# A change to a kernel

A Trainium2 kernel in Tile. Each change is traced through the code before it is run; then its result is given, and at the end why.

## The inputs

From the reference program:

~~~python
D_MODEL = 2048
BATCH = 1
SEQ = 256
DEPTH = 1
DEC_BATCH = 8
DEC_SEQ = 8
PAST_LEN = 2048
PAGE_SIZE = 128
GLA_HEADS = 4
GLA_DK = D_MODEL // 2 // GLA_HEADS
GLA_DV = D_MODEL // GLA_HEADS
GLA_GATE_RANK = 16
GLA_GATE_TAU = 16.0
GLA_CHUNK = 64
SSD_INNER = 2 * D_MODEL
SSD_HEAD_DIM = 64
SSD_HEADS = SSD_INNER // SSD_HEAD_DIM
SSD_GROUPS = 8
SSD_HPG = SSD_HEADS // SSD_GROUPS
SSD_STATE = 128
SSD_CONV = 4
SSD_CONV_DIM = SSD_INNER + 2 * SSD_GROUPS * SSD_STATE
SSD_CHUNK = 64
D_FF = ((8 * D_MODEL // 3 + 255) // 256) * 256
N_ADA = 6
EPS = 1e-6
SPLIT_SIZES = (GLA_HEADS * GLA_DK, GLA_HEADS * GLA_DK, GLA_HEADS * GLA_DV, GLA_HEADS * GLA_DV,
               GLA_GATE_RANK, SSD_INNER, SSD_CONV_DIM, SSD_HEADS, 2 * D_MODEL)
N_IN = sum(SPLIT_SIZES)
kernel_name = "hybrid_gla_ssd_adaln_decoder_step"
_first_inputs = setup_inputs
_narrow_inputs = setup_inputs
~~~

The reference program's inputs, by name, type and shape:

~~~text
x_prompt: float32 [1, 256, 2048]
x_sample: float32 [8, 8, 2048]
c_prompt: float32 [1, 2048]
c_sample: float32 [8, 2048]
state_gla: float32 [1, 8, 4, 256, 512]
state_ssm: float32 [1, 8, 64, 64, 128]
state_conv: float32 [1, 8, 3, 6144]
w_ada: float32 [1, 2048, 12288]
b_ada: float32 [1, 12288]
w_in: float32 [1, 2048, 20560]
w_gla_gate: float32 [1, 16, 1024]
b_gla_gate: float32 [1, 1024]
gla_norm: float32 [1, 512]
w_gla_proj: float32 [1, 2048, 2048]
conv_w: float32 [1, 4, 6144]
conv_b: float32 [1, 6144]
dt_bias: float32 [1, 64]
A_log: float32 [1, 64]
d_skip: float32 [1, 64]
ssd_norm: float32 [1, 4096]
w_ssd_proj: float32 [1, 4096, 2048]
w_mix_out: float32 [1, 2048, 2048]
w_ffn_in: float32 [1, 2048, 11264]
w_ffn_out: float32 [1, 5632, 2048]
final_norm: float32 [2048]
~~~

## The kernel

This version passes the check below. Parts that the changes do not touch are left out, as marked.

~~~python
from contextlib import ExitStack
import numpy as np
import concourse.bass as bass
import concourse.bacc as bacc
import concourse.tile as tile
from concourse import mybir
from concourse.bass_utils import run_bass_kernel_spmd
F32 = mybir.dt.float32
F32R = mybir.dt.float32r
I32 = mybir.dt.int32
AF = mybir.ActivationFunctionType
ALU = mybir.AluOpType
PSUM = bass.MemoryType.PSUM
DRAM = bass.MemoryType.DRAM
D = 2048
NT = 320
NP = 256
NS = 64
KT = 16
EPS = 1e-6
GH = 4
NG = 8
FFC = (8, 8, 6)
ADA_ORDER = [1, 5, 2, 6, 3, 7] + list(range(8, 24))
NQ = 21
N_S = 10
N_ST = 10
N_N = 5
GATE_Q = 1
FLUSH = 2
SPARE = (8, 16)
AHEAD0 = 4
AHEAD = 4
NORM_SLOTS = (2, 5)
S_AHEAD = 2
GLA_ORDER = ("i5", "i7", "p0", "i6", "i8", "p1", "i10", "i9", "p2", "i11")
C_MASK = 0
C_SEL = 448
C_ROW = 512
C_N = 516
E_ONES = 0
E_IDENT = 128
E_BA = 256
E_N = 352
V_GN = 0
V_SN = 4
V_FN = 36
V_DS = 52
V_CB = 84
V_CW = 132
V_N = 324
def hybrid_kernel(tc, ctx, a, o):
    nc = tc.nc
    V, S, G = nc.vector, nc.scalar, nc.gpsimd
    const = ctx.enter_context(tc.tile_pool(name="const", bufs=1))
    stage = ctx.enter_context(tc.tile_pool(name="stage", bufs=2))
    pool = ctx.enter_context(tc.tile_pool(name="pool", bufs=1))
    psum = ctx.enter_context(tc.tile_pool(name="psum", bufs=1, space=PSUM))
    dram = ctx.enter_context(tc.tile_pool(name="dram", bufs=1, space=DRAM))
    ctx.enter_context(tc.manual_schedule(engines={mybir.EngineType.PE}))
    def qtile(dt=F32, name="q"):
        t = pool.tile([128, 4, NT], dt, tag="q", bufs=NQ, name=name)
        return t
    def stile(shape, dt=F32, name="s"):
        t = pool.tile(shape, dt, tag="s", bufs=N_S, name=name)
        return t
    def ntile(shape, dt=F32, name="n"):
        t = pool.tile(shape, dt, tag="n", bufs=N_N, name=name)
        return t
    def mm_ps():
        t = psum.tile([128, 512], F32, tag="mm", bufs=4, name="mm")
        return t
    def ax_ps(name="ax"):
        t = psum.tile([128, 512], F32, tag="ax", bufs=3, name=name)
        return t
    erl = const.tile([128, E_N], F32)
    cst = const.tile([128, C_N], F32)
    vec = const.tile([128, V_N], F32)
# ... lines 79 to 82 left out
    eps_t = const.tile([128, 1], F32)
    one_t = const.tile([128, 1], F32)
    mod = const.tile([128, 96, 9], F32)
    V.memset(eps_t, EPS)
    V.memset(one_t, 1.0)
    def tt(eng, out, in0, in1, op):
        return eng.tensor_tensor(out=out, in0=in0, in1=in1, op=op)
    def act(out, in_, func, **kw):
        return S.activation(out=out, in_=in_, func=func, **kw)
    class Tensor:
        last = None
        def matmul(self, *args, **kw):
            Tensor.last = nc.tensor.matmul(*args, **kw)
        def transpose(self, *args, **kw):
            Tensor.last = nc.tensor.transpose(*args, **kw)
    T = Tensor()
    def now(x):
        if Tensor.last is not None:
            after(x, Tensor.last)
        return x
    def after(x, y):
        tc.add_manual_dep(x.ins, y.ins.name, mybir.DependencyInfo(mybir.DependencyClass.NoSync, mybir.DependencyReason.DATA),
                          reason="take the buffer no earlier than its data")
    def split(hi, lo, src, eng=V):
        first = S.copy(hi, src)
        return first, tt(eng, lo, src, hi.bitcast(F32), ALU.subtract)
    class Background:
        def __init__(self):
            self.queue = []
            self.wait = 0
        def add(self, gen):
            self.queue.append(gen)
        def tick(self):
            if self.wait > 0:
                self.wait -= 1
                return
            if self.queue:
                try:
                    self.wait = next(self.queue[0]) or 0
                except StopIteration:
                    self.queue.pop(0)
        def drain(self):
            while self.queue:
                self.wait = 0
                self.tick()
    bg = Background()
    def load_raw(src, spare=False):
        if spare:
            raw = pool.tile([128, 1024], F32, tag="q", bufs=NQ, name="araw")
        else:
            raw = stage.tile([128, 1024], F32, tag="raw", bufs=4, name="raw")
        load = nc.sync.dma_start(raw, src)
        if spare:
            now(load)
        return raw
    def split_w(raw):
        whi = stage.tile([128, 1024], F32R, tag="whi", bufs=3, name="whi")
        wlo = stage.tile([128, 1024], F32R, tag="wlo", bufs=3, name="wlo")
        return (whi, wlo), split(whi, wlo, raw)
    class Stream:
        def __init__(self, plan):
            self.plan = plan
            self.raws = []
            self.parts = []
            self.used = 0
            self.hold = []
        def fetch(self, n):
            while len(self.raws) < min(self.used + n, len(self.plan)):
                name, i, q, h = self.plan[len(self.raws)]
                self.raws.append(load_raw(a[name][i, q, :, h * 1024:(h + 1) * 1024]))
        def ahead(self, n):
            self.fetch(n)
            while len(self.parts) < min(self.used + n, len(self.plan)):
                i = len(self.parts)
                part, ops = split_w(self.raws[i])
                self.parts.append(part)
                hold = self.hold.pop(0) if self.hold else None
                for x, y in zip(ops, hold or ()):
                    after(x, y)
        def take(self, name):
            assert self.plan[self.used] == name, (self.plan[self.used], name)
            self.ahead(1)
            self.used += 1
            return self.parts[self.used - 1]
    STAGES = ((0, (0,)), (0, (1,)), (1, (0, 1)), (2, (0, 1)), (3, (0, 1)))
    COLS = (1, 2, 4, 3, 0)
    def win(i):
        return [("w_in", i, q) for q in range(4)]
    def plan():
        p = []
        for w in GLA_ORDER:
            p += win(int(w[1:])) if w[0] == "i" else [("w_gp", int(w[1:]), n) for n in range(4)]
        for g in range(NG):
            base = 12 + 5 * (g // 2)
# ... lines 177 to 179 left out
            p += win(base + 2 + 2 * (g % 2))
            p += [("w_gp", 3, n) for n in range(4)] if g == 0 else [("w_sp", g - 1, n) for n in range(4)]
        for c in range(4):
            p += win(32 + c)
# ... lines 184 to 195 left out
    c_s = const.tile([128, KT, 32], F32)
# ... lines 197 to 200 left out
    class Ada:
        def __init__(self):
            self.units = []
            for h in range(2):
                for c in (0, 4):
                    self.units += [(a["w_adf"][c // 4, h, u], c, 2 * h, 2, u) for u in range(2)]
            for j, c in enumerate(ADA_ORDER):
                self.units += [(a["w_ada"][j, q], c, 0, 4, q) for q in range(4)]
            self.loaded = []
            self.parts = []
            self.ps = None
            self.hold = None
        def load(self, small=False, spare=False):
            if self.units:
                src, c, b0, nb, q = self.units.pop(0)
                if small:
                    raws = []
                    for h in range(4):
                        raw = stile([128, 512], name="araw")
                        now(nc.sync.dma_start(raw, src[:, h * 512:(h + 1) * 512]))
                        raws.append(raw)
                else:
                    raws = [load_raw(src[:, h * 1024:(h + 1) * 1024], spare or c < 8) for h in range(2)]
                self.loaded.append((c, b0, nb, q, raws))
        def preload(self):
            if len(self.units) > 4 and not self.loaded:
                self.load()
        def mm(self):
            self.flush()
            self.unit()
        def unit(self):
            if not self.loaded:
                return
            c, b0, nb, q, raws = self.loaded.pop(0)
            if q == 0:
                t = psum.tile([128, 512], F32, tag="ad", bufs=1, name="ad")
                self.ps = t
            w = 128 * nb
            m = 2048 // w
            n = m // len(raws)
            for j in range(m):
                T.matmul(self.ps[32 * (j % 4):32 * (j % 4) + 32, :w], c_s[:, m * q + j, :],
                         raws[j // n][:, (j % n) * w:(j % n) * w + w], start=q == 0 and j < 4,
                         stop=q == nb - 1 and j >= m - 4, tile_position=(0, 32 * (j % 4)))
            if q == nb - 1:
                part = stile([128, 512], name="adap")
                S.copy(part[:, :w], self.ps[:, :w])
                self.parts.append((c, b0, nb, part))
        def flush(self):
            while self.parts:
                c, b0, nb, part = self.parts.pop(0)
                p2 = ax_ps("p2")
                for i in range(nb):
                    T.transpose(p2[:, 128 * i:128 * i + 128], part[:, i * 128:(i + 1) * 128], ident)
                blk = 4 * c + b0
                dst = mod[:, blk:blk + nb, :]
                bias = erl[:, E_BA + blk:E_BA + blk + nb].unsqueeze(2).to_broadcast([128, nb, 9])
                src = pool.tile([128, nb, 9], F32, tag="ada", bufs=1, name="strips")
                V.tensor_reduce(out=src, in_=p2[:, 0:128 * nb].rearrange("p (a j m) -> p a m j", j=4, m=32)[:, :, 0:9],
                                axis=mybir.AxisListType.X, op=ALU.add)
                if c // 4 in (1, 4):
                    x = V.scalar_tensor_tensor(out=dst, in0=src, scalar=1.0, in1=bias, op0=ALU.add, op1=ALU.add)
                else:
                    x = tt(V, dst, src, bias, ALU.add)
                if self.hold:
                    after(x, self.hold)
                    self.hold = None
                if c // 4 == 2:
                    V.tensor_scalar(out=dst, in0=dst, scalar1=0.5, scalar2=None, op0=ALU.mult)
        def busy(self):
            return bool(self.units or self.loaded)
    ada = Ada()
    def block(ps, wh, wl, xh, xl, start, stop):
        T.matmul(ps, wh, xh, start=start, stop=False)
        T.matmul(ps, wh, xl, start=False, stop=False)
        T.matmul(ps, wl, xh, start=False, stop=stop)
    def quad_mm(pss, name, xq, first, last, evac, n_ada, apart, later):
        xh, xl = xq
        if n_ada:
            ada.load()
        for h in range(2):
            wh, wl = stream.take(name + (h,))
            for mb in range(4):
                for k2 in range(2):
                    kk = 2 * h + k2
                    c = k2 * 512 + mb * 128
                    block(pss[mb][:, :NT], wh[:, c:c + 128], wl[:, c:c + 128],
                          xh[:, kk], xl[:, kk], first and kk == 0, last and kk == 3)
                if mb == 0:
                    stream.ahead(1 if apart and last and h == 1 else S_AHEAD)
                if h == 0 and mb == 1 and later is not None:
                    later()
                if last and h == 1 and evac is not None:
                    evac(mb, pss)
                bg.tick()
        if n_ada:
            ada.mm()
    quad_no = [0]
    ada_every = [0]
    def gemm(names, quads, evac, apart=False):
        pss = [mm_ps() for _ in range(4)]
        n = len(names)
        for q in range(n):
            quad_no[0] += 1
            xq = quads(q) if callable(quads) else quads[q]
            quad_mm(pss, names[q], xq, q == 0, q == n - 1, evac,
                    1 if ada_every[0] and len(ada.units) > 4 and quad_no[0] % ada_every[0] == 0 and not ada.loaded else 0, apart,
                    (lambda: quads(q + 1)) if callable(quads) and q + 1 < n else None)
    def rstd_from(accs, n):
        ps = ax_ps("sum")
        for i, acc in enumerate(accs):
            T.matmul(ps[:, :NT], ones, acc, start=i == 0, stop=i == len(accs) - 1)
        r = ntile([128, NT], name="rstd")
        act(r, ps[:, :NT], AF.Sqrt, scale=1.0 / n, bias=eps_t)
        V.reciprocal(r, r)
        return r
    TOK = ((0, 0), (128, 0), (192, 64))
    def rstd_sums(ps, accs):
        for tb, (t0, _) in enumerate(TOK):
            for i, acc in enumerate(accs):
                T.matmul(ps[:, tb:tb + 1], acc[:, t0:t0 + 128], ones[:, 0:1], start=i == 0, stop=i == len(accs) - 1)
    def rstd_rows(ps, n):
        v = const.tile([128, 3], F32, name="v")
        act(v, ps[:, 0:3], AF.Sqrt, scale=1.0 / n, bias=eps_t)
        V.reciprocal(v, v)
        for tb, (t0, skip) in enumerate(TOK):
            T.matmul(ps[:, 64 + t0 + skip:192 + t0], v[:, tb:tb + 1].to_broadcast([128, 128]), ident[:, skip:],
                     start=True, stop=True)
        return ps[:, 64:64 + NT]
    def sqrt_table(x):
        after(S.preload_act_table_set("sqrt_and_others"), x)
    def sq_acc(acc, src, first, eng):
        if first:
            act(acc, src, AF.Square)
        else:
            s = ntile([128, NT], name="sq")
            act(s, src, AF.Square)
            tt(eng, acc, acc, s, ALU.add)
    def bc_seq(blk):
        return mod[:, blk, 1:9].unsqueeze(2).to_broadcast([128, 8, 8])
    def seqs(t):
        return t[:, NP:NT].rearrange("p (b t) -> p b t", t=8)
    def modulate(f, hi, lo, k, b_sc, b_sh):
        act(f[:, :NP], f[:, :NP], AF.Identity, scale=mod[:, b_sc + k, 0:1], bias=mod[:, b_sh + k, 0:1])
        fs = seqs(f)
        tt(V, fs, fs, bc_seq(b_sc + k), ALU.mult)
        tt(V, fs, fs, bc_seq(b_sh + k), ALU.add)
        return split(hi[:, k], lo[:, k], f)
    dt_tok = const.tile([128, 3, 64], F32)
    cs_tok = const.tile([128, 3, 64], F32)
    nd_tok = const.tile([128, 64], F32)
    dL_tok = const.tile([128, 2, 64], F32)
    dtL_tok = const.tile([64, 64], F32)
    xs_tok = const.tile([128, 512], F32)
    ws = const.tile([128, 8, 64], F32)
    w_pad = [xs_tok, ws]
    ecs_r = const.tile([128, 64], F32)
    cs_d = dram.tile([64, NT], F32)
    def ssd_prep(xd):
# ... lines 360 to 364 left out
        eA = const.tile([64, 1], F32)
# ... lines 366 to 398 left out
        for tb in range(3):
            w = 128 if tb < 2 else 64
            T.transpose(ps[:w, 64 * tb:64 * tb + 64], dt[:, 128 * tb:128 * tb + w], ident[:64, :64])
            T.transpose(ps[:w, 192 + 64 * tb:256 + 64 * tb], cs[:, 128 * tb:128 * tb + w], ident[:64, :64])
# ... lines 403 to 407 left out
        ps = ax_ps("prep")
        T.transpose(ps[:, 0:64], nd[:, 0:128], ident[:64, :64])
        for tb in range(2):
            T.transpose(ps[:, 64 + 64 * tb:128 + 64 * tb], dL[:, 128 * tb:128 * tb + 128], ident[:64, :64])
        T.transpose(ps[0:64, 192:256], dtL, ident[:64, :64])
        T.matmul(ps[:, 320:384], c2[:, 320:448], cs_tok[0:64, 2], start=True, stop=True)
        V.tensor_copy(nd_tok, ps[:, 0:64])
        V.tensor_copy(dL_tok.rearrange("p a b -> p (a b)"), ps[:, 64:192])
        V.tensor_copy(dtL_tok, ps[0:64, 192:256])
        act(ecs_r, ps[:, 320:384], AF.Exp)
    row = cst[0:96, C_ROW:C_ROW + 4]
    def stack_stationary(R):
        hs = stile([96, 4, 128], F32R, name="hs")
        tt(G, hs, R.bitcast(F32).unsqueeze(1).to_broadcast([96, 4, 128]),
           row.unsqueeze(2).to_broadcast([96, 4, 128]), ALU.mult)
        return hs
    def quarter(i):
        return slice(32 * i, 32 * i + 32)
    def stack_v(x, hf):
        m = stile([96, 512], F32R, name="mv")
        src = x[quarter(hf)]
        S.copy(m[quarter(hf)], src)
        S.copy(m[quarter(2)], src)
        tt(V, m[quarter(1 - hf)], src, m[quarter(hf)].bitcast(F32), ALU.subtract)
        return m
    def stack_k(ps, hf, n):
        R = pool.tile([96, n, 128], F32R, tag="k", bufs=3, name="R")
        src = ps[quarter(hf), 0:128 * n].rearrange("p (a b) -> p a b", a=n)
        S.copy(R[quarter(0)], src)
        S.copy(R[quarter(1)], src)
        tt(V, R[quarter(2)], src, R[quarter(hf)].bitcast(F32), ALU.subtract)
        return [stack_stationary(R[:, i]) for i in range(n)]
    ya = [None] * 4
    yb = [None] * 4
    class GlaHead:
        r = None
    heads = [GlaHead() for _ in range(4)]
    def gla_gate(H, hd):
        gw = pool.tile([128, 256], F32, tag="k", bufs=3, name="gw")
        nc.sync.dma_start(gw[64:81], a["wg"][hd])
        d64 = ntile([128, NT], name="d64")
        now(nc.sync.dma_start(d64, a["d64"]))
        t3 = qtile(name="ge")
        H.eb, H.enb = eb, enb = t3[:, 0:2], t3[:, 2:4]
        t4 = qtile(name="gd")
        H.ed, H.qe = ed, _ = t4[:, 0:2], t4[:, 2:4]
        for kb in range(2):
            ps = ax_ps("gate")
            T.matmul(ps[:, :NT], gw[64:81, kb * 128:kb * 128 + 128], glr[64:81], start=True, stop=True)
            ab = ntile([128, NT], name="ab")
            mn = ntile([128, NT], name="mn")
            first = act(ab, ps[:, :NT], AF.Abs)
            if kb == 0:
                table = S.preload_act_table_set("natural_log_exp_and_others")
                after(table, first)
            V.tensor_scalar(out=mn, in0=ps[:, :NT], scalar1=0.0, scalar2=None, op0=ALU.min)
            after(act(ab, ab, AF.Exp, scale=-1.0), table)
            act(ab, ab, AF.Ln, bias=one_t)
            tt(V, mn, mn, ab, ALU.subtract)
            b, d = ab, mn
            V.tensor_tensor_scan(out=b, data0=d64, data1=mn,
                                 initial=0.0, op0=ALU.mult, op1=ALU.add)
            act(eb[:, kb], b, AF.Exp, scale=1.0 / 16)
            act(enb[:, kb], b, AF.Exp, scale=-1.0 / 16)
            bp = b[:, :NP].rearrange("p (c t) -> p c t", t=64)
            tt(V, d[:, :NP].rearrange("p (c t) -> p c t", t=64),
               bp[:, :, 63:64].to_broadcast([128, 4, 64]), bp, ALU.subtract)
            tt(V, seqs(d), seqs(b)[:, :, 7:8].to_broadcast([128, 8, 8]), seqs(b), ALU.subtract)
            act(ed[:, kb], d, AF.Exp, scale=1.0 / 16)
            yield
    def gla_begin(hd, apart=False):
        H = heads[hd]
        H.hd = hd
        H.gate = gla_gate(H, hd)
        next(H.gate)
        if not apart:
            next(H.gate)
        H.KK = []
        for kb in range(2):
            kkt = pool.tile([128, 1280], F32, tag="q", bufs=NQ, name="KK")
            now(G.memset(kkt[:, 64:128], 0.0))
            now(G.memset(kkt[:, 704:768], 0.0))
            H.KK.append(kkt)
        H.qpad = stile([128, 2, 8, 32], name="qpad")
        now(G.memset(H.qpad, 0.0))
        H.kx = stile([128, 2, 128], name="kx")
        H.kes = H.kx[:, :, 64:128]
        return H
    def gla_qk(H, mb, pss):
        kb = mb % 2
        ps = pss[mb]
        if mb < 2:
            qe, qpad = H.qe, H.qpad
            V.scalar_tensor_tensor(out=qe[:, kb], in0=ps[:, :NT], scalar=1.0 / 16, in1=H.eb[:, kb],
                                   op0=ALU.mult, op1=ALU.mult)
            for hf in range(2):
                G.tensor_copy(qpad[:, kb, 4 * hf:4 * hf + 4, 8 * hf:8 * hf + 8],
                              qe[:, kb, NP + 32 * hf:NP + 32 * hf + 32].rearrange("p (b t) -> p b t", t=8))
            return
        kk, ed, enb = H.KK[kb], H.ed, H.enb
        p4 = ps[:, :NP].rearrange("p (c t) -> p c t", t=64)
        ke = bass.AP(tensor=kk.tensor, offset=kk.offset, ap=[list(kk.ap[0]), [320, 4], [1, 64]])
        kd = bass.AP(tensor=kk.tensor, offset=kk.offset + 256, ap=[list(kk.ap[0]), [320, 4], [1, 64]])
        tt(V, kd, p4, ed[:, kb, :NP].rearrange("p (c t) -> p c t", t=64), ALU.mult)
        tt(V, ke, p4, enb[:, kb, :NP].rearrange("p (c t) -> p c t", t=64), ALU.mult)
        tt(V, H.kes[:, kb], ps[:, NP:NT], enb[:, kb, NP:], ALU.mult)
        tt(V, H.kx[:, kb, 0:64], ps[:, NP:NT], ed[:, kb, NP:], ALU.mult)
        for i in (1, 2, 3):
            G.tensor_scalar(out=kk[:, 256 * (i + 1):256 * (i + 1) + 64 * i],
                            in0=kk[:, 256 * i:256 * i + 64 * i],
                            scalar1=H.eb[:, kb, 64 * i + 63:64 * i + 64], scalar2=None, op0=ALU.mult)
    class States:
        def __init__(self, srcs, dsts):
            self.srcs, self.dsts = srcs, dsts
            self.tiles = []
        def load(self, n):
            while len(self.tiles) < min(len(self.srcs), n):
                st = pool.tile([128, 512], F32, tag="st", bufs=N_ST, name="st")
                now(nc.sync.dma_start(st, self.srcs[len(self.tiles)]))
                self.tiles.append(st)
        def read(self, ps, stationary, n, start, stop):
            self.load(4 * n + 8)
            for j in range(4):
                T.matmul(ps[32 * j:32 * j + 32, :], stationary[j], self.tiles[4 * n + j],
                         start=start, stop=stop, tile_position=(0, 32 * j))
        def update(self, n, j, k, v, apply):
            i = 4 * n + j
            ps = ax_ps("upd")
            T.matmul(ps, k, v, start=True, stop=True)
            apply(self.tiles[i], ps)
            nc.sync.dma_start(self.dsts[i], self.tiles[i])
    def gla_work(H):
        hd, vT, KK, qe, kx = H.hd, H.vT, H.KK, H.qe, H.kx
        order = [(4 * hf + j, kb) for hf in range(2) for kb in range(2) for j in range(4)]
        states = States([a["S_gla"][hd, b, kb] for b, kb in order], [o["gla_s"][hd, b, kb] for b, kb in order])
        yield 6 if hd else 12
        states.load(4)
        yield 4
        psK = ax_ps("kT")
        for kb in range(2):
            T.transpose(psK[0:64, 128 * kb:128 * kb + 128], kx[:, kb, 0:64], ident)
        ps = ax_ps("vT")
        for mb in range(4):
            T.transpose(ps[0:64, 128 * mb:128 * mb + 128], vT[:, mb, NP:], ident)
        S.copy(xs_tok[0:64], ps[0:64])
        hst = [stack_k(psK, hf, 2) for hf in range(2)]
        ada.preload()
        yield 4
        psA = ax_ps("inter")
        for n in range(4):
            hf, kb = divmod(n, 2)
            if kb == 0:
                mv = stack_v(xs_tok, hf)
            states.read(psA, [H.qpad[:, kb, 4 * hf + j] for j in range(4)], n, n == 0, n == 3)
            ada.unit()
            yield 1
            for j in range(4):
                tok = NP + 8 * (4 * hf + j) + 7
                def decay(st, ps, kb=kb, tok=tok):
                    V.scalar_tensor_tensor(out=st, in0=st, scalar=H.eb[:, kb, tok:tok + 1], in1=ps,
                                           op0=ALU.mult, op1=ALU.add)
                states.update(n, j, hst[hf][kb][:, j], mv, decay)
                if j == 0:
                    ada.flush()
                if j == 1 and n < 3:
                    ada.preload()
                yield 1
        inter = stile([128, 512], name="inter")
        S.copy(inter, psA)
        vt = []
        for tb in range(2):
            ps = ax_ps("vT")
            for mb in range(4):
                T.transpose(ps[:, 128 * mb:128 * mb + 128], vT[:, mb, 128 * tb:128 * tb + 128], ident)
            v = stile([128, 512], name="vtok")
            S.copy(v, ps)
            vt.append(v)
            yield
        att = stile([128, 448], name="att")
        now(G.memset(att, 0.0))
        ps = ax_ps("att")
        for i in range(4):
            for kb in range(2):
                T.matmul(ps[:, 64 * i:64 * i + 64], KK[kb][:, 256 * i:256 * i + 128],
                         qe[:, kb, 64 * i:64 * i + 64], start=kb == 0, stop=kb == 1)
        yield
        for i in (2, 3):
            for kb in range(2):
                T.matmul(ps[:, 128 + 64 * i:192 + 64 * i], KK[kb][:, 256 * i + 128:256 * i + 256],
                         qe[:, kb, 64 * i:64 * i + 64], start=kb == 0, stop=kb == 1)
        for kb in range(2):
            T.matmul(ps[0:64, 384:448], H.kes[:, kb], qe[:, kb, NP:], start=kb == 0, stop=kb == 1)
        V.copy_predicated(att[:, 0:384], mask[:, 0:384].bitcast(I32), ps[:, 0:384])
        V.copy_predicated(att[0:64, 384:448], mask[0:64, 384:448].bitcast(I32), ps[0:64, 384:448])
        yield
        inter = stile([128, 512], name="inter")
        S.copy(inter, psA)
        k4 = stile([128, 2, 256], name="k4")
        for sb in range(2):
            ps = ax_ps("k4")
            for kb in range(2):
                T.transpose(ps[:, 128 * kb:128 * kb + 128], KK[kb][:, 1024 + 128 * sb:1152 + 128 * sb], ident)
            S.copy(k4[:, sb], ps[:, 0:256])
            yield
        oT = qtile(name="oT")
        ss = ntile([128, NT], name="ss")
        for mb in range(4):
            c = slice(128 * mb, 128 * mb + 128)
            ps = ax_ps("o")
            T.matmul(ps[:, 0:256], vt[0][:, c], att[:, 0:256], start=True, stop=False)
            T.matmul(ps[:, 128:256], vt[1][:, c], att[:, 256:384], start=False, stop=True)
            T.matmul(ps[:, 256:320], xs_tok[0:64, c], att[0:64, 384:448], start=True, stop=False)
            T.matmul(ps[:, 256:320], inter[:, c], sel, start=False, stop=True)
            S.copy(oT[:, mb], ps[:, :NT])
            sq_acc(ss, oT[:, mb], mb == 0, G)
            yield
        yield 4
        while H.r is None:
            yield
        rs = rstd_from([ss], 512)
        H.hi = qtile(F32R, name="ohi")
        H.lo = qtile(F32R, name="olo")
        for mb in range(4):
            V.scalar_tensor_tensor(out=oT[:, mb], in0=oT[:, mb], scalar=vec[:, V_GN + mb:V_GN + mb + 1],
                                   in1=rs, op0=ALU.mult, op1=ALU.mult)
            tt(G, oT[:, mb], oT[:, mb], H.r[:, mb], ALU.mult)
            split(H.hi[:, mb], H.lo[:, mb], oT[:, mb])
        for kb in range(2):
            ps = ax_ps("fin")
            for sb in range(2):
                T.matmul(ps, k4[:, sb, 128 * kb:128 * kb + 128], vt[sb], start=sb == 0, stop=sb == 1)
                yield
            fs = stile([128, 512], name="fs")
            S.copy(fs, ps)
            nc.sync.dma_start(o["gla_p"][hd, kb], fs)
    def accumulate(acc_q, mb, ps, first):
        dst = acc_q[:, mb]
        if first:
            S.copy(dst, ps[:, :NT])
        else:
            tt(V, dst, dst, ps[:, :NT], ALU.add)
    def project(w, g, hl, acc_q, first, name):
        for n in range(4):
            if first:
                yt = qtile(name=name)
                acc_q[n] = yt
            gemm([(w, g, n)], [hl], lambda mb, pss, n=n: accumulate(acc_q[n], mb, pss[mb], first))
    def gla_proj(H):
        project("w_gp", H.hd, (H.hi, H.lo), ya, H.hd == 0, "ya")
    nc.sync.dma_start(erl, a["erl"])
    xq = []
    for q in range(4):
        x = qtile(name="x")
        nc.sync.dma_start(x, a["xT"][:, 4 * q:4 * q + 4])
        xq.append(x)
    for _ in range(4):
        ada.load()
    acc = ntile([128, NT], name="ss")
    for k in range(KT):
        sq_acc(acc, xq[k // 4][:, k % 4], k == 0, V)
    r1 = rstd_from([acc], D)
    def normed(q, h):
        part = xq[q][:, 2 * h:2 * h + 2]
        return tt(V, part, part, r1.unsqueeze(1).to_broadcast([128, 2, NT]), ALU.mult)
    ada.hold = normed(0, 0)
    for _ in range(4):
        ada.mm()
    ada.flush()
    now(nc.sync.dma_start(cst, a["cst"]))
    now(nc.sync.dma_start(vec, a["vec"]))
    dtv = const.tile([64, 2], F32)
    now(nc.sync.dma_start(dtv, a["dtv"]))
    hq = []
    def next_h(q, ks):
        if q == len(hq):
            hi = qtile(F32R, name="hh")
            lo = qtile(F32R, name="hl")
            hq.append((hi, lo))
        hi, lo = hq[q]
        for k in ks:
            ops = modulate(xq[q][:, k], hi, lo, k, 16 + 4 * q, 4 * q)
        return ops
    stream.fetch(4)
    for _ in range(AHEAD0):
        ada.load()
    cols = {ci: qtile(name="col") for ci in COLS}
    for t in w_pad:
        G.memset(t, 0.0)
    glr = const.tile([128, NT], F32)
    V.memset(glr[64:96], 1.0)
    stream.hold = [None, next_h(0, (0, 1))]
    for si, (q, halves) in enumerate(STAGES):
        hi, lo = hq[q]
        n_units = 4 if si == 0 else 8 if si < 4 else 0
        slots = 4 * len(COLS) * len(halves)
        spare = SPARE[len(halves) - 1]
        slot = 0
        done = 0
        if si < 4:
            nq, nh = STAGES[si + 1]
        if si == 4:
            m_ps = ax_ps("misc")
# ... lines 710 to 715 left out
        for ci in COLS:
            dst = cols[ci]
            stream.fetch(len(halves) + 4)
            if si == 4 and ci == 2:
                gla_begin(0)
            pss = [mm_ps() for _ in range(4)]
            for n, h in enumerate(halves):
                wh, wl = stream.take(("w_in", ci, q, h))
                for mb in range(4):
                    for k2 in range(2):
                        kk = 2 * h + k2
                        c = k2 * 512 + mb * 128
                        block(pss[mb][:, :NT], wh[:, c:c + 128], wl[:, c:c + 128], hi[:, kk], lo[:, kk],
                              n == 0 and k2 == 0, n == len(halves) - 1 and k2 == 1)
                    if n == len(halves) - 1:
                        if mb == 0:
                            stream.ahead(2)
                        accumulate(dst, mb, pss[mb], si == 0)
                    slot += 1
                    if si < 4 and slot in NORM_SLOTS[:len(nh)]:
                        now(normed(nq, nh[NORM_SLOTS.index(slot)]))
                    if len(ada.units) > 64 and len(ada.loaded) < AHEAD:
                        ada.load()
                    if done < n_units and (done + 1) * (slots - spare) <= slot * n_units:
                        ada.mm()
                        done += 1
                    elif si < 4 and slot == slots - spare + FLUSH:
                        ada.flush()
                        next_h(nq, [2 * h + k for h in nh for k in range(2)])
                        if si == 3:
                            mraw = qtile(name="mraw").rearrange("p a b -> p (a b)")
                            now(nc.sync.dma_start(mraw, a["w_misc"]))
                            mhi = qtile(F32R, name="mhi").rearrange("p a b -> p (a b)")
                            mlo = qtile(F32R, name="mlo").rearrange("p a b -> p (a b)")
                            split(mhi, mlo, mraw)
    r0, vT0, qk1, vT1 = cols[2], cols[1], cols[3], cols[4]
    qk0 = [cols[0][:, i] for i in range(4)]
    H = heads[0]
    for mb in range(4):
        gla_qk(H, mb, qk0)
    H.vT = vT0
    H = gla_begin(1)
    H.vT = vT1
    for mb in range(4):
        gla_qk(H, mb, [qk1[:, i] for i in range(4)])
    for mb in range(4):
        act(r0[:, mb], r0[:, mb], AF.Silu)
    heads[0].r = r0
    bg.add(gla_work(heads[0]))
    def gla_qk_gemm(hd):
        H = gla_begin(hd, True)
        def quads(q):
            if q == GATE_Q:
                next(H.gate, None)
            return hq[q]
        gemm(win(3 * hd), quads, lambda mb, pss: gla_qk(H, mb, pss))
    def gla_v_gemm(hd):
        H = heads[hd]
        H.vT = qtile(name="vT")
        gemm(win(3 * hd + 1), hq, lambda mb, pss: S.copy(H.vT[:, mb], pss[mb][:, :NT]))
    def gla_r_gemm(hd):
        H = heads[hd]
        r = qtile(name="r")
        def evac(mb, pss):
            act(r[:, mb], pss[mb][:, :NT], AF.Silu)
            if mb == 3:
                H.r = r
        gemm(win(3 * hd + 2), hq, evac)
    def gla_next(hd):
        bg.drain()
        bg.add(gla_work(heads[hd]))
        gla_proj(heads[hd - 1])
    gla_r_gemm(1)
    gla_v_gemm(2)
    gla_next(1)
    bg.add(ssd_prep(xd))
    gla_qk_gemm(2)
    gla_r_gemm(2)
    gla_next(2)
    gla_v_gemm(3)
    gla_qk_gemm(3)
    gla_next(3)
    gla_r_gemm(3)
    prev = heads[3]
    ada_every[0] = 4
    def conv_evac(ck, dst, cvs, cvo):
        def f(mb, pss):
            ps = pss[mb]
            u = stile([128, 352], name="u")
            us = u[:, 259:347].rearrange("p (b t) -> p b t", t=11)
            first = S.copy(u[:, 3:259], ps[:, :NP])
            after(G.memset(u[:, 0:3], 0.0), first)
            after(G.tensor_copy(us[:, :, 0:3], cvs[:, mb].rearrange("p (b t) -> p b t", t=3)), first)
            S.copy(us[:, :, 3:11], seqs(ps))
            G.tensor_copy(cvo[:, mb, 0:3], u[:, 256:259])
            G.tensor_copy(cvo[:, mb, 3:27].rearrange("p (b t) -> p b t", t=3), us[:, :, 8:11])
            i = 4 * ck + mb
            cw = V_CW + 4 * i
            av = ntile([128, 352], name="cacc")
            V.tensor_scalar(out=av[:, 0:344], in0=u[:, 0:344], scalar1=vec[:, cw:cw + 1],
                            scalar2=vec[:, V_CB + i:V_CB + i + 1], op0=ALU.mult, op1=ALU.add)
            for k in (1, 2, 3):
                V.scalar_tensor_tensor(out=av[:, 0:344], in0=u[:, k:k + 344], scalar=vec[:, cw + k:cw + k + 1],
                                       in1=av[:, 0:344], op0=ALU.mult, op1=ALU.add)
            act(dst[:, mb, :NP], av[:, 0:256], AF.Silu)
            act(seqs(dst[:, mb]), av[:, 259:347].rearrange("p (b t) -> p b t", t=11)[:, :, 0:8], AF.Silu)
            if mb == 3:
                nc.sync.dma_start(o["conv_o"][ck], cvo)
        return f
    def conv_gemm(ck, wi, name):
        cvs = pool.tile([128, 4, 24], F32, tag="cvs", bufs=1, name="cvs")
        now(nc.sync.dma_start(cvs, a["conv_s"][ck]))
        cvo = pool.tile([128, 4, 27], F32, tag="cvo", bufs=1, name="cvo")
        dst = qtile(name=name)
        gemm(win(wi), hq, conv_evac(ck, dst, cvs, cvo))
        return dst
    def bc8(x):
        return x.unsqueeze(2).to_broadcast([x.shape[0], 8, 64])
    def v8(x):
        return x.rearrange("p (h d) -> p h d", d=64)
    class SsdGroup:
        pass
    def ssd_work(W):
        g, xs = W.g, W.xs
        Bc, Cc = W.bcm[:, 2 * (g % 2)], W.bcm[:, 2 * (g % 2) + 1]
        hsl = slice(8 * g, 8 * g + 8)
        states = States([a["S_ssm"][g, b] for b in range(8)], [o["ssm_s"][g, b] for b in range(8)])
        states.load(4)
        csb = []
        for i in range(2):
            t = qtile(name="csb")
            src = bass.AP(tensor=cs_d.tensor, offset=cs_d.offset + (8 * g + 4 * i) * NT,
                          ap=[[0, 128], [NT, 4], [1, NT]])
            now(nc.sync.dma_start(t, src))
            csb.append(t)
        cpad = pool.tile([128, 8, 32], F32, tag="k", bufs=3, name="cpad")
        now(G.memset(cpad, 0.0))
        for hf in range(2):
            G.tensor_copy(cpad[:, 4 * hf:4 * hf + 4, 8 * hf:8 * hf + 8],
                          Cc[:, NP + 32 * hf:NP + 32 * hf + 32].rearrange("p (b t) -> p b t", t=8))
        ecs = pool.tile([128, 8, 8], F32, tag="ecs", bufs=1, name="ecs")
        for i in range(2):
            act(ecs[:, 4 * i:4 * i + 4], csb[i][:, :, NP + 7::8], AF.Exp)
        yield 4
        ps = ax_ps("bT")
        T.transpose(ps[0:64, 0:128], Bc[:, NP:], ident)
        hst = [stack_k(ps, hf, 1)[0] for hf in range(2)]
        yield 4
        ps = ax_ps("xT")
        for mb in range(4):
            T.transpose(ps[0:64, 128 * mb:128 * mb + 128], xs[:, mb, NP:], ident)
        xl = stile([64, 512], name="xl")
        tt(V, v8(xl), v8(ps[0:64]), bc8(dtL_tok[:, hsl]), ALU.mult)
        tt(V, v8(xs_tok[0:64]), v8(ps[0:64]), bc8(dt_tok[0:64, 2, hsl]), ALU.mult)
        ada.preload()
        yield 4
        psA = ax_ps("inter")
        for hf in range(2):
            mv = stack_v(xl, hf)
            states.read(psA, [cpad[:, 4 * hf + j] for j in range(4)], hf, hf == 0, hf == 1)
            ada.unit()
            for j in range(4):
                st = states.tiles[4 * hf + j]
                tt(G, v8(st), v8(st), bc8(ecs[:, :, 4 * hf + j]), ALU.mult)
            yield 1
            for j in range(4):
                states.update(hf, j, hst[hf][:, j], mv, lambda st, ps: tt(V, st, st, ps, ALU.add))
                if j == 0:
                    ada.flush()
                if j == 1 and hf == 0:
                    ada.preload()
                yield 1
        inter = stile([128, 512], name="inter")
        tt(V, v8(inter), v8(psA), bc8(ecs_r[:, hsl]), ALU.mult)
        ps = ax_ps("cb")
        T.matmul(ps[:, 0:256], Bc[:, 0:128], Cc[:, 0:256], start=True, stop=True)
        T.matmul(ps[:, 256:384], Bc[:, 128:256], Cc[:, 128:256], start=True, stop=True)
        T.matmul(ps[0:64, 384:448], Bc[:, 256:320], Cc[:, 256:320], start=True, stop=True)
        cb = stile([128, 448], name="cb")
        tt(V, cb[:, 0:384], ps[:, 0:384], mask[:, 0:384], ALU.mult)
        tt(V, cb[0:64, 384:448], ps[0:64, 384:448], mask[0:64, 384:448], ALU.mult)
        wt = ws[0:64]
        for i in range(2):
            now(tt(V, wt[:, 4 * i:4 * i + 4], csb[i][0:64, :, NP:],
                   cs_tok[0:64, 2, 8 * g + 4 * i:8 * g + 4 * i + 4].unsqueeze(2).to_broadcast([64, 4, 64]),
                   ALU.subtract))
        V.tensor_scalar(out=wt, in0=wt, scalar1=0.0, scalar2=None, op0=ALU.min)
        act(wt, wt, AF.Exp)
        tt(V, wt, wt, cb[0:64, 384:448].unsqueeze(1).to_broadcast([64, 8, 64]), ALU.mult)
        yield
        xdt = []
        for tb in range(2):
            ps = ax_ps("xT")
            for mb in range(4):
                T.transpose(ps[:, 128 * mb:128 * mb + 128], xs[:, mb, 128 * tb:128 * tb + 128], ident)
            xt = stile([128, 512], name="xdt")
            tt(V, v8(xt), v8(ps), bc8(dt_tok[:, tb, hsl]), ALU.mult)
            xdt.append(xt)
            yield
        ps = ax_ps("bT")
        for tb in range(2):
            T.transpose(ps[:, 128 * tb:128 * tb + 128], Bc[:, 128 * tb:128 * tb + 128], ident)
        bt = stile([128, 2, 128], name="bt")
        S.copy(bt, ps[:, 0:256].rearrange("p (a b) -> p a b", a=2))
        xL = []
        for tb in range(2):
            xl = stile([128, 512], name="xL")
            tt(G, v8(xl), v8(xdt[tb]), bc8(dL_tok[:, tb, hsl]), ALU.mult)
            xL.append(xl)
        yield 3
        ps = ax_ps("fin")
        for tb in range(2):
            T.matmul(ps, bt[:, tb], xL[tb], start=tb == 0, stop=tb == 1)
            yield
        fs = stile([128, 512], name="fs")
        S.copy(fs, ps)
        nc.sync.dma_start(o["ssm_p"][g], fs)
        def weights(h):
            cbr = csb[h // 4][:, h % 4]
            hh = 8 * g + h
            w = pool.tile([128, 384], F32, tag="w", bufs=4, name="w")
            now(act(w[:, 0:128], cbr[:, 0:128], AF.Relu, scale=-1.0, bias=cs_tok[:, 0, hh:hh + 1]))
            now(act(w[:, 128:256], cbr[:, 128:256], AF.Relu, scale=-1.0, bias=nd_tok[:, hh:hh + 1]))
            now(act(w[:, 256:384], cbr[:, 128:256], AF.Relu, scale=-1.0, bias=cs_tok[:, 1, hh:hh + 1]))
            act(w, w, AF.Exp, scale=-1.0)
            tt(G, w, w, cb[:, 0:384], ALU.mult)
            return w
        ahead = [weights(0), weights(1)]
        yield 4
        for j in range(4):
            if j < 3:
                ahead += [weights(2 * j + 2), weights(2 * j + 3)]
            ps = ax_ps("y")
            w = [ahead.pop(0), ahead.pop(0)]
            for cols, lhs, rhs, first in (
                    (slice(0, 256), xdt[0], lambda e: w[e][:, 0:256], True),
                    (slice(128, 256), xdt[1], lambda e: w[e][:, 256:384], False),
                    (slice(256, 320), xs_tok, lambda e: ws[:, 2 * j + e], True),
                    (slice(256, 320), inter, lambda e: sel, False)):
                for e in range(2):
                    h = 2 * j + e
                    T.matmul(ps[64 * e:64 * e + 64, cols], lhs[:, 64 * h:64 * h + 64], rhs(e), start=first,
                             stop=not first, tile_position=(0, 64 * e))
            i = 4 * g + j
            V.scalar_tensor_tensor(out=xs[:, j], in0=xs[:, j], scalar=vec[:, V_DS + i:V_DS + i + 1],
                                   in1=ps[:, :NT], op0=ALU.mult, op1=ALU.add)
            yield 4
    def ssd_finish(W):
        g, xs = W.g, W.xs
        while not W.zdone:
            yield
        ss = ntile([128, NT], name="ss")
        for j in range(4):
            tt(V if j == 3 else G, xs[:, j], xs[:, j], W.z[:, j], ALU.mult)
            sq_acc(ss, xs[:, j], j == 0, V)
        yield 8
        rs = rstd_from([ss], 512)
        W.hi = qtile(F32R, name="yhi")
        W.lo = qtile(F32R, name="ylo")
        for j in range(4):
            i = 4 * g + j
            V.scalar_tensor_tensor(out=xs[:, j], in0=xs[:, j], scalar=vec[:, V_SN + i:V_SN + i + 1],
                                   in1=rs, op0=ALU.mult, op1=ALU.mult)
            split(W.hi[:, j], W.lo[:, j], xs[:, j])
        yield 8
    def ssd_proj(W):
        project("w_sp", W.g, (W.hi, W.lo), yb, W.g == 0, "yb")
    ya_d = dram.tile([4, 128, 4, NT], F32)
    bcm = None
    wprev = None
    for g in range(NG):
        gp, gi = g // 2, g % 2
        if gi == 0:
            bcm = conv_gemm(3 * gp, 12 + 5 * gp, "bcm")
        W = SsdGroup()
        W.g, W.bcm = g, bcm
        W.xs = conv_gemm(3 * gp + 1 + gi, 12 + 5 * gp + 1 + 2 * gi, "xs")
        W.zdone = False
        bg.drain()
        bg.add(ssd_work(W))
        bg.add(ssd_finish(W))
        W.z = qtile(name="z")
        def evac_z(mb, pss):
            act(W.z[:, mb], pss[mb][:, :NT], AF.Silu)
            W.zdone = mb == 3
        gemm(win(12 + 5 * gp + 2 + 2 * gi), hq, evac_z)
        if g == 0:
            gla_proj(prev)
            for n in range(4):
                nc.sync.dma_start(ya_d[n], ya[n])
        else:
            ssd_proj(wprev)
        wprev = W
    mq = []
    for c in range(4):
        m = qtile(name="m")
        now(nc.sync.dma_start(m, ya_d[c]))
        def evac_a(mb, pss, m=m):
            t = ntile([128, NT], name="th")
            act(t, pss[mb][:, :NT], AF.Tanh, scale=0.5)
            V.scalar_tensor_tensor(out=m[:, mb], in0=t, scalar=1.0, in1=m[:, mb], op0=ALU.add, op1=ALU.mult)
        gemm(win(32 + c), hq, evac_a)
        if c == 0:
            bg.drain()
            ssd_proj(wprev)
        hi = qtile(F32R, name="mhi")
        lo = qtile(F32R, name="mlo")
        def evac_b(mb, pss, m=m, c=c, hi=hi, lo=lo):
            t = ntile([128, NT], name="th")
            act(t, pss[mb][:, :NT], AF.Tanh, scale=0.5)
            V.scalar_tensor_tensor(out=yb[c][:, mb], in0=t, scalar=1.0, in1=yb[c][:, mb],
                                   op0=ALU.add, op1=ALU.mult)
            tt(V, m[:, mb], m[:, mb], yb[c][:, mb], ALU.add)
            split(hi[:, mb], lo[:, mb], m[:, mb])
        gemm(win(36 + c), hq, evac_b)
        mq.append((hi, lo))
    def residual(dst, ps, blk):
        V.scalar_tensor_tensor(out=dst[:, :NP], in0=ps[:, :NP], scalar=mod[:, blk, 0:1], in1=dst[:, :NP],
                               op0=ALU.mult, op1=ALU.add)
        t = pool.tile([128, 8, 8], F32, tag="rs", bufs=2, name="rt")
        tt(V, t, seqs(ps), bc_seq(blk), ALU.mult)
        return tt(V, seqs(dst), seqs(dst), t, ALU.add)
    def last_apart(accs, src, i):
        if i < KT - 1:
            sq_acc(accs[0], src, i == 0, G if i == 12 else V)
            return None
        sq = ntile([128, NT], name="sq")
        accs.append(sq)
        return act(sq, src, AF.Square)
    x1, xf = [], []
    def scale2(f, k, n=3):
        act(f[:, k, :NP], x1[n][:, k, :NP], AF.Identity, scale=mod[:, 64 + 4 * n + k, 0:1])
        tt(V, seqs(f[:, k]), seqs(x1[n][:, k]), bc_seq(64 + 4 * n + k), ALU.mult)
    acc2 = ntile([128, NT], name="ss")
    accs2 = [acc2]
    for n in range(4):
# ... lines 1052 to 1056 left out
        def evac_m(mb, pss, x=x, n=n, f=f):
            done = residual(x[:, mb], pss[mb], 32 + 4 * n + mb)
            sq = last_apart(accs2, x[:, mb], 4 * n + mb)
            if n == 3:
                if mb == 0:
                    sqrt_table(done)
                if mb == 3:
                    stream.hold = [(sq, done)]
                return
            scale2(f, mb, n)
        if n == 3:
            ada_every[0] = 0
            for i in range(4):
                ada.load(i < 2, True)
        gemm([("w_mix", n, q) for q in range(4)], mq, evac_m, n == 3)
    for _ in range(2):
        ada.mm()
    ps2 = ax_ps("sum")
    rstd_sums(ps2, accs2)
    ada.mm()
    r2 = rstd_rows(ps2, D)
    ada.mm()
    def ada_end():
        yield 2
        ada.flush()
    bg.add(ada_end())
    h2 = []
    def next_h2(q):
        if q == len(h2):
# ... lines 1086 to 1088 left out
            for k in range(4):
# ... lines 1090 to 1099 left out
                tt(V, lo[:, k, NP:], f[:, k, NP:], hi[:, k, NP:].bitcast(F32), ALU.subtract)
                if q == 0 and k == 1:
                    stream.hold = [(x, y)]
            h2.append((hi, lo))
# ... lines 1104 to 1107 left out
    for pi, nch in enumerate(FFC):
# ... lines 1109 to 1114 left out
            def evac_f(mb, pss, c=c):
                if mb < 2:
                    return
                i = 2 * c + mb - 2
                hi, lo = aq[i // 4]
                t = ntile([128, NT], name="sg")
                act(t, pss[mb - 2][:, :NT], AF.Silu)
                tt(V, t, t, pss[mb][:, :NT], ALU.mult)
                split(hi[:, i % 4], lo[:, i % 4], t)
            gemm([("w_fi", c0 + c, q) for q in range(4)], next_h2, evac_f)
        for n in range(4):
            def evac_o(mb, pss, n=n, pi=pi):
                x = x1[n][:, mb]
                done = residual(x, pss[mb], 80 + 4 * n + mb)
                if pi == len(FFC) - 1 and n == 3 and mb == 0:
                    sqrt_table(done)
                if pi == len(FFC) - 1:
                    last_apart(accs3, x, 4 * n + mb)
                    S.mul(x, x, vec[:, V_FN + 4 * n + mb:V_FN + 4 * n + mb + 1])
# ... lines 1134 to 1143 left out
def _pack(w):
    k, n = w.shape
    return np.ascontiguousarray(
        w.reshape(k // 512, 4, 128, n // 512, 512).transpose(3, 0, 2, 1, 4)).reshape(n // 512, k // 512, 128, 2048)
def _cols(v):
    return np.ascontiguousarray(v.reshape(-1, 128).T)
# ... lines 1150 to 1173 left out
def _conv_blocks():
    order = []
    for gp in range(4):
        g0, g1 = 2 * gp, 2 * gp + 1
        order += [32 + g0, 40 + g0, 32 + g1, 40 + g1]
        order += [4 * g0 + i for i in range(4)] + [4 * g1 + i for i in range(4)]
    return np.array(order)
def kernel(**inputs):
# ... lines 1182 to 1235 left out
    a = {k: nc.dram_tensor(k, v.shape, mybir.dt.from_np(v.dtype), kind="ExternalInput").ap()
         for k, v in arr.items()}
    o = {k: nc.dram_tensor(k, s, F32, kind="ExternalOutput").ap() for k, s in outs.items()}
# ... lines 1239 to 1259 left out
~~~

## The check

Each version is built for the chip and then run in the instruction-level simulator with its race detector on. The run must end, and the outputs must be finite and agree with the reference within bounds. A version can fail by a data race, a semaphore race, a deadlock, NaN or inf, wrong values, a read of memory that it has not written, or a refusal by the build. The simulator fills memory that was never written with NaN and refuses most reads of bytes that still belong to an earlier tile. Tile gives a tile its slot at its first write; tiles of one tag take their slots in the order in which the code first writes them, while other ready work may be reordered; a deadlock over slots is found when the kernel is built.

## Change 1, to the kernel above

~~~diff
--- before.py
+++ after.py
@@ -560,6 +560,8 @@
                 mv = stack_v(xs_tok, hf)
             states.read(psA, [H.qpad[:, kb, 4 * hf + j] for j in range(4)], n, n == 0, n == 3)
             ada.unit()
+            if n < 3:
+                ada.preload()
             yield 1
             for j in range(4):
                 tok = NP + 8 * (4 * hf + j) + 7
@@ -569,9 +571,7 @@
                 states.update(n, j, hst[hf][kb][:, j], mv, decay)
                 if j == 0:
                     ada.flush()
-                if j == 1 and n < 3:
-                    ada.preload()
-                yield 1
+                yield 2
         inter = stile([128, 512], name="inter")
         S.copy(inter, psA)
         vt = []
@@ -874,6 +874,8 @@
             mv = stack_v(xl, hf)
             states.read(psA, [cpad[:, 4 * hf + j] for j in range(4)], hf, hf == 0, hf == 1)
             ada.unit()
+            if hf == 0:
+                ada.preload()
             for j in range(4):
                 st = states.tiles[4 * hf + j]
                 tt(G, v8(st), v8(st), bc8(ecs[:, :, 4 * hf + j]), ALU.mult)
@@ -882,9 +884,7 @@
                 states.update(hf, j, hst[hf][:, j], mv, lambda st, ps: tt(V, st, st, ps, ALU.add))
                 if j == 0:
                     ada.flush()
-                if j == 1 and hf == 0:
-                    ada.preload()
-                yield 1
+                yield 2
         inter = stile([128, 512], name="inter")
         tt(V, v8(inter), v8(psA), bc8(ecs_r[:, hsl]), ALU.mult)
         ps = ax_ps("cb")
~~~

### Trace

1. Diff by hunk.
 - `gla_work`, after `ada.unit()`: `ada.preload()` for n < 3, two tiles of tag `raw` (bufs 4) and two sync DMAs.
 - `gla_work`, update loop: the preload at j == 1 is gone and `yield 1` becomes `yield 2`. PE emission positions of `upd`, `p2` and later `ax` tiles move.
 - `ssd_work`, after `ada.unit()`: preload for hf == 0, tag `raw`.
 - `ssd_work`, update loop: same removal, same `yield 2`.
 - No shape, bank or index changes.

2. Does the ada count survive? Per GLA head: one initial preload, units at n = 0..3, preloads after n = 0, 1, 2, giving four loads and four units as before. Per SSD group there are two of each. `unit()` pops first, so `not self.loaded` holds at the moved preload.

3. Could `not ada.loaded` in `gemm` now skip more quads? `yield k` resumes k+1 ticks later. SSD work does hf 0 at tick 16. Formerly it was loaded at 20 and used at 26; now it is loaded at 16 and used at 30. The fourth z quad begins after tick 24, so it is skipped in both. The projection's fourth quad begins after tick 56 with nothing loaded. The totals stay equal.

4. Raw slots: two of the four are held longer while stream raws use the other two. Slots come from a free pool, and each stream raw is freed by its split. This closes.

5. Slots of tag `q` (NQ = 21) come next, since longer background work keeps them longer. Take `gla_next(1)`: after the drain, `gla_work(heads[1])` starts. `gla_proj(heads[0])` takes 4 quads x 8 = ticks 1..32, `gla_qk_gemm(2)` ticks 33..64, and `gla_r_gemm(2)` starts before tick 65.

6. Live `q` tiles as `gla_begin(2, True)` runs: `hq` 8; `ya` 4; head 1's `ge`, `gd`, two `KK`, `vT1`, `r` = 6; head 2's `vT` = 1. The sum is 19, head 0's `hi`/`lo` being done with after the projection. `gla_gate` adds `ge`, `gd`: 21, full. The two new `KK` tiles (first written by `now(G.memset(kkt[:, 64:128], 0.0))`) need two releases from head 1.

7. Which head 1 tiles go first? `ge` holds `eb`, read by `decay` through n = 3, j = 3. `vT1` is read by the `vT` transposes after the loop. `gd` (`qe`) and `KK` last until the `att` matmuls or later, and `r` until the end.

8. Old ticks for head 1: 1, 8, 13, then n = 0 at 18, n = 1 at 28, n = 2 at 38, n = 3 at 48, with updates 50, 52, 54, 56; `vT` transposes at 58 and 59. Thus `ge` and `vT1` are freed by PE work emitted by tick 59. The evacuation of `pss[2]` by `gla_qk` is emitted around tick 63. Both `KK` tiles get slots in time.

9. New ticks: n = 0 at 18, n = 1 at 32, n = 2 at 46, n = 3 at 60; updates at 62, 65, 68, 71; transposes at 74 and 75. So neither `ge` nor `vT1` can be freed before the matmul emitted at tick 71.

10. Does PE need the `KK` slot sooner? `gemm` takes `pss = [mm_ps() for _ in range(4)]` and tag `mm` has bufs=4. In `gla_r_gemm(2)`, quad 0, mb = 0 and 1 reuse banks freed by the `qe` writes. Mb = 2 (emitted between ticks 66 and 67) needs the bank of qk's `pss[2]`, freed only after `tt(V, kd, p4, ...)` and `tt(V, ke, p4, ...)`. Those write `KK[0]`, whose memset has no slot.

11. Can PE run the later update first? PE is under `manual_schedule(engines={mybir.EngineType.PE})`, so its order is the code's, and the Trainium skill's TensorE page says matmuls start and complete in program order. The cycle: mb = 2 matmul of `w_in` 8 waits for qk `pss[2]`; its evacuation waits for `KK`; `KK` waits for head 1's `ge`; its last `decay` waits for the n = 3, j = 3 `upd` matmul, which stands behind the waiting matmul. `ssd_prep` is queued behind head 1's work, so its hidden lines cannot release anything here.

12. Could another `q` tile be free? Spare ada raws use `q` only for c < 8 or `spare`, and here c starts at 8 with spare false. Any hidden live `q` tile would only worsen the count.

13. Phase A (head 0's work) peaks at 21 with `vT2`: head 0's 6, head 1's 5, `r1`, `vT2` and `hq` 8. It fits without a release. The SSD hunks are met later.

14. Weighing: the ada order and raw slots close, while the slot cycle at head 1 is fixed by PE order and does not depend on timing. The forecast is a deadlock over tag `q`, found at build.

Verdict before the run: it deadlocks (chance of passing: 5 in 100).

### Result

The version deadlocked.

~~~text
DeadlockException: Deadlock detected!
Tile KK_3460 (needed by I-3461, InstMemset from kernel.py::488) is waiting for a slot of tag 'q' of pool 'pool' (bufs=21); all of that tag's slots are held by KK_2229, KK_2232, col_251, gd_2197, gd_3443, ge_2196, ge_3442, hh_1157, hh_1591, hh_258, hh_771, hl_1158, hl_1592, hl_259, hl_772, r_2262, vT_2582, ya_3063, ya_3140, ya_3238, ya_3341.
Tile whi_3878 (needed by I-3880, InstTensorCopy from kernel.py::107) is waiting for a slot of tag 'whi' (without tag= or offset=, a tile's tag is its name) of pool 'stage' (bufs=3); all of that tag's slots are held by whi_3728, whi_3772, whi_3840.
Tile mm_3830 (needed by I-3854, InstMatmult from kernel.py::95) is waiting for a slot of tag 'mm' (without tag= or offset=, a tile's tag is its name) of pool 'psum' (bufs=4); all of that tag's slots are held by mm_3471, mm_3472, mm_3828, mm_3829.
Tile raw_4082 (needed by I-4083, InstDMACopy from kernel.py::134) is waiting for a slot of tag 'raw' (without tag= or offset=, a tile's tag is its name) of pool 'stage' (bufs=4); all of that tag's slots are held by raw_3876, raw_3910, raw_3967, raw_4025.
If the tiles on a line above must be live at the same time, raise bufs= for their tag or give some of them another tag.
  line 1239, in kernel: with tile.TileContext(nc) as tc:
~~~

## Trying a fix

Steps 6 to 11 found this: KK_3460 lacks one of 21 `q` slots, ge_2196 and col_251 are head 1's late pair, and mm_3830 blocks their matmuls. Head 1's `yield 2` is the fault; restoring 1 there alone supplies both releases, while NQ would cost more SBUF.

~~~diff
--- before.py
+++ after.py
@@ -572,5 +572,5 @@
                 if j == 0:
                     ada.flush()
-                yield 2
+                yield 1 if hd == 1 else 2
         inter = stile([128, 512], name="inter")
         S.copy(inter, psA)
~~~

Head 1 emits its last update at tick 56 and the `vT` transposes at 58 and 59, ahead of the matmul after tick 66, so two slots free in time. Heads 0 and 2 drain before another projection, and head 3 reaches only 18 tiles before `bcm`. The risk left is the wider spacing in heads 2, 3 and SSD, whose `s`, `n` and `ax` order the first deadlock hid. Chance of passing: 85 in 100.

The patched version passed the check.

The pass confirms that restoring head 1's `yield 1` ends the slot cycle, and that the wider spacing of the other heads and of SSD builds beside it. The patch cures the fault, was not run on a chip, and gives up head 1's spacing; no run tested the moved preloads alone. One forecast number is off: "reaches only 18 tiles" misses the 19 during `gla_proj(heads[2])`, whose `hi` and `lo` are still live. Nor is head 2 safe because it drains before another projection: `gla_proj(heads[1])` and `gla_begin(3, True)` both come before that drain. It is safe because `gla_v_gemm(3)` stands in between, so the evacuation of `pss[2]` that needs `KK` is emitted around tick 95, after head 2's last update at tick 71 and its `vT` transposes at 74 and 75.

## Why change 1 failed

When a tag is full, a slot can serve a new tile only if the PE work that its last use is, or waits for, is emitted ahead of the first PE instruction that, through any chain of waits, needs that slot. This follows from `manual_schedule` on PE and from matmuls completing in program order. Before the change head 1's reads came early enough, though tag `q` was already full; nothing else protected these lines.

On a chip. The build stops while the instructions are being ordered, so no program exists and nothing reaches a chip.

The trace in hindsight. The forecast was right, by the real cause; steps 9 to 11 decided it. Step 6's count agrees with the holders that the message names, which settles step 12's doubt about a hidden `q` tile. Step 13 leaves the SSD hunks open; the patched version keeps them and passes, so they bring no fault of their own beside the repaired head.

To carry over. When background work moves under a fixed PE order, recompute, for each tag that fills up, where the PE work behind the last uses of its tiles is emitted, and check that enough slots are freed by work ahead of the first PE instruction that transitively needs one.
